# A change to a kernel

A Trainium2 kernel in raw Bass. Each change is traced through the code before it is run; then its result is given, and at the end why.

## The inputs

From the reference program:

~~~python
D_MODEL = 1024
BATCH = 1
SEQ = 512
DEPTH = 2
DEC_BATCH = 8
DEC_SEQ = 8
PAST_LEN = 1024
PAGE_SIZE = 128
HEAD_DIM = 64
SWA_WIDTH = D_MODEL // 2
N_Q_HEADS = SWA_WIDTH // HEAD_DIM
N_KV_HEADS = 2
Q_PER_KV = N_Q_HEADS // N_KV_HEADS
KV_WIDTH = N_KV_HEADS * HEAD_DIM
WINDOW = 128
ROPE_THETA = 500000.0
ROT_DIM = HEAD_DIM // 4
POOL_WINDOWS = (2, 4, 8, 16)
N_POOL_GROUPS = 4
POOL_WIDTH = D_MODEL // 4
POOL_GROUP = POOL_WIDTH // N_POOL_GROUPS
POOL_STATE = max(POOL_WINDOWS) - 1
N_MEM = 256
N_X_HEADS = 4
X_WIDTH = N_X_HEADS * HEAD_DIM
N_BRANCH = 3
IN_COLS = POOL_WIDTH + SWA_WIDTH + 2 * KV_WIDTH + X_WIDTH + N_BRANCH * D_MODEL
SPLITS = (POOL_WIDTH,
          POOL_WIDTH + SWA_WIDTH,
          POOL_WIDTH + SWA_WIDTH + KV_WIDTH,
          POOL_WIDTH + SWA_WIDTH + 2 * KV_WIDTH,
          POOL_WIDTH + SWA_WIDTH + 2 * KV_WIDTH + X_WIDTH)
D_FF = 256 * math.ceil(8 * D_MODEL / 3 / 256)
ALPHA = (2 * DEPTH) ** 0.25
BETA = (8 * DEPTH) ** -0.25
~~~

The reference program's inputs, by name, type and shape:

~~~text
x_prompt: float32 [1, 512, 1024]
x_sample: float32 [8, 8, 1024]
cache_swa_k: float32 [2, 8, 128, 2, 64]
cache_swa_v: float32 [2, 8, 128, 2, 64]
state_pool: float32 [2, 8, 15, 256]
cache_mem_k: float32 [2, 8, 256, 4, 64]
cache_mem_v: float32 [2, 8, 256, 4, 64]
mem_prompt: float32 [1, 256, 1024]
w_mem_k: float32 [2, 1024, 256]
w_mem_v: float32 [2, 1024, 256]
ffn1_w_gate: float32 [2, 1024, 2816]
ffn1_w_up: float32 [2, 1024, 2816]
ffn1_w_down: float32 [2, 2816, 1024]
ln1_g: float32 [2, 1024]
ln1_b: float32 [2, 1024]
w_in: float32 [2, 1024, 4352]
pool_mix: float32 [2, 4, 64, 64]
pool_scale: float32 [2, 256]
attn_sink: float32 [2, 8]
w_br_pool: float32 [2, 256, 1024]
w_br_swa: float32 [2, 512, 1024]
w_br_cross: float32 [2, 256, 1024]
w_o: float32 [2, 1024, 1024]
ln2_g: float32 [2, 1024]
ln2_b: float32 [2, 1024]
ffn2_w_gate: float32 [2, 1024, 2816]
ffn2_w_up: float32 [2, 1024, 2816]
ffn2_w_down: float32 [2, 2816, 1024]
ln3_g: float32 [2, 1024]
ln3_b: float32 [2, 1024]
~~~

## The kernel

This version passes the check below. Parts that the changes do not touch are left out, as marked.

~~~python
from contextlib import ExitStack
import concourse.bass as bass
from concourse import mybir
F32 = mybir.dt.float32
F32R = mybir.dt.float32r
ALU = mybir.AluOpType
ACT = mybir.ActivationFunctionType
AX = mybir.AxisListType
L = 2
P = 128
D = 1024
KC = D // P
# ... lines 13 to 39 left out
SEQ = []
# ... lines 41 to 43 left out
FU = len(SEQ)
PROD = 7 * FU
# ... lines 46 to 48 left out
def place(u, prod, first, late):
    if u == 0 and prod in first:
        return first.index(prod) + 1
    if prod in ("P4", "P3"):
        return 5 + 7 * u + ("P4", "P3").index(prod) + (1 if u + 1 in (FU, late) else 2)
    if prod == "P1":
        return 5 + 7 * (u - 1) + (3 if u == late else 1)
    return 5 + 7 * (u - 1) + 4 + ("P6", "P5", "P7", "P2").index(prod)
FIRST_RUN = ("P1", "P2", "P6", "P5", "P7")
FIRST_FILL = ("P1", "P6", "P5", "P7", "P2")
SLOT = {"P1": 0, "P6": 1, "P5": 2, "P7": 3, "P2": 4, "P4": 5, "P3": 6}
QUARTER = {"P1": 0, "P2": 1, "P4": 3}
SUM = {"P5": 0, "P6": 1, "P7": 2, "P3": 3}
FORM = {"P1": 0, "P2": 1, "P3": 2, "P5": 3, "P7": 4, "P6": 5, "P4": 6}
# ... lines 63 to 91 left out
def build(nc, wblk, wg, wd2, wd3, x0, mem0, cst_d, par_d, mks_d, mvs_d, kcs_d, vcs_d, sps_d,
          y_out, kT_out, v_out, poolp_out, pools_out, mk_out, mv_out, kc_out, vc_out):
    with ExitStack() as ctx:
# ... lines 95 to 120 left out
        hiA, loA = at("hiA", o_wa, [4 * 512], F32R), at("loA", o_wa + 8192, [4 * 512], F32R)
        rawA = at("rawA", o_wa + 16384, [2048])
        hiB, loB = at("hiB", o_wb, [3 * 512], F32R), at("loB", o_wb + 6144, [3 * 512], F32R)
        rawB = at("rawB", o_wb + 12288, [2048])
        sums = at("sums", o_wb + 20480, [4, 512])
        fraw = [rawA, rawB]
        raw = rawA[:, :].rearrange("p (s n) -> p s n", s=2)
        wh = hiA[:, :].rearrange("p (s n) -> p s n", s=2)
        wl = loA[:, :].rearrange("p (s n) -> p s n", s=2)
# ... lines 130 to 165 left out
        S = ctx.enter_context(nc.psum_tensor("S", [P, 2, 512], F32))
# ... lines 167 to 180 left out
        fraw_in = [sem("fraw_in0"), sem("fraw_in1")]
# ... lines 182 to 185 left out
        f_hi, f_lo, f_lo_p, f_sum = sem("f_hi"), sem("f_lo"), sem("f_lo_p"), sem("f_sum")
# ... lines 187 to 219 left out
        def done(fb, u, prod):
            if u < 0:
                return done(fb - 1, FU - 1, prod) if fb else 1
# ... lines 223 to 225 left out
        def lo_count(fb, u, prod):
            return 4 + (fb * FU + u) * 4 + ("P6", "P5", "P7", "P3").index(prod) + 1
        def lo_p_count(fb, u, prod):
            return 6 + (fb * FU + u) * 3 + ("P1", "P2", "P4").index(prod) + 1
        def unit_count(fb, u):
            return 2 + fb * FU + u + 1
# ... lines 232 to 237 left out
        def slot(parts, prod, n):
            s = SLOT[prod]
            return parts[s // 4][:, (s % 4) * 512:(s % 4) * 512 + n]
        def quarter(u, prod, n):
            return fraw[u % 2][:, QUARTER[prod] * n:QUARTER[prod] * n + n]
# ... lines 243 to 266 left out
                    return t[:, 0:1, :].rearrange("p a (b k) -> p a b k", b=2)
                return t[:, 0:512].rearrange("p (a b k) -> p a b k", a=1, b=2)
            if t is S:
                return t[:, :, :].rearrange("p a (b k) -> p a b k", b=2)
            return t[:, :].rearrange("p (a b k) -> p a b k", a=2, b=2)
        def out_parts(i):
            g = GROUPS[i]
            o = TP[:, 0, :]
            if g[0] == "swa":
                a = g[2] * HD
                return [(lambda y: y[a:a + HD, 2:6, g[1] * WIN:(g[1] + 1) * WIN],
                         o[a:a + HD, :].rearrange("p (g t) -> p g t", g=4))]
            if g[0] == "cross":
                return [(lambda y: y[:, 6:8, g[1] * WIN:(g[1] + 1) * WIN],
                         o[:, 0:256].rearrange("p (c t) -> p c t", c=2))]
            if g[0] == "swa_sample":
                return [(lambda y, kv=kv, gg=gg: y[kv * HD:(kv + 1) * HD, 2 + gg, T_PROMPT:T].rearrange("p (b t) -> p b t", b=8),
                         o.rearrange("p (b kv g t) -> p b kv g t", b=8, kv=2, g=4)[kv * HD:(kv + 1) * HD, :, kv, gg, :])
                        for kv in range(2) for gg in range(4)]
            return [(lambda y, c=c, h=h: y[h * HD:(h + 1) * HD, 6 + c, T_PROMPT:T].rearrange("p (b t) -> p b t", b=8),
                     o.rearrange("p (c b h t) -> p c b h t", c=2, b=8, h=4)[h * HD:(h + 1) * HD, c, :, 2 * c + h, :])
                    for c in range(2) for h in range(2)]
        def first_key(group):
            return WIN if group[0] == "swa" and group[1] == 0 else 0
        @block.sync
        def _(sp):
            def load_pair(qq):
                for s in range(2):
                    b = qq * 2 + s
                    if b >= 2:
                        sp.wait_ge(w_lo, b - 1)
                    sp.dma_start(raw[:, s, :], wblk[b]).then_inc(raw_in[s], 16)
            def load_unit(l, f, u):
                fb = l * 2 + f
                if u >= 2 or (f == 0 and l > 0):
                    before = (fb, u - 2) if u >= 2 else (fb - 1, FU + u - 2)
                    sp.wait_ge(f_lo_p, lo_p_count(*before, "P4"))
                elif u == 0:
                    sp.wait_ge(w_lo, 2 * (pq(l, PAIRS) if f else PAIR_MEM))
                elif f == 1:
                    sp.wait_ge(blk_done, 2 * pq(l, Q_WO))
                unit = SEQ[u]
                if unit[0] == "G":
                    src = wg[fb * FC + unit[1]]
                elif unit[1] == 0:
                    src = wd2[fb * 4 + unit[2]]
                else:
                    src = wd3[fb * 12 + (unit[1] - 1) * 4 + unit[2]]
                sp.dma_start(fraw[u % 2][:, 0:4 * P * pairs_of(unit)], src).then_inc(fraw_in[u % 2], 16)
            for s in range(2):
                sp.dma_start(mem[:, 4 * s:4 * s + 4, :], mem0[:, 4 * s:4 * s + 4, :]).then_inc(mem_in[s], 16)
                sp.dma_start(raw[:, s, :], wblk[s]).then_inc(raw_in[s], 16)
            load_pair(1)
            sp.dma_start(x[:, :, :], x0).then_inc(x_in, 16)
            load_pair(2)
            sp.dma_start(cst[:, :], cst_d).then_inc(cst_in, 16)
            load_pair(3)
            load_unit(0, 0, 1)
            load_unit(0, 0, 0)
            sp.dma_start(par[:, :], par_d[0]).then_inc(par_in, 16)
            sp.wait_ge(pair_free[1], PAIR_MEM + 1)
            sp.wait_ge(pair_free[0], PAIR_MEM + 1)
            for l in range(L):
                sp.dma_start(mk_out[l], mtmp[:, l, 0:2 * N_MEM]).then_inc(mem_out, 16)
                sp.dma_start(mv_out[l], mtmp[:, l, 2 * N_MEM:]).then_inc(mem_out, 16)
            for l in range(L):
                for u in range(2, FU):
                    load_unit(l, 0, u)
                    if u == 6 and l > 0:
                        sp.wait_ge(xf_full, xf_full_count(l - 1, 2, 1, KC - 1))
                        sp.dma_start(par[:, :], par_d[l]).then_inc(par_in, 16)
                    if u == 8:
                        src = kcs_d[l].rearrange("p (b k) -> p b k", b=DEC_B)[:, :, DEC_T:WIN]
                        sp.dma_start(kc_out[l], src).then_inc(stored, 16)
                        sp.dma_start(vc_out[l], vcs_d[l, DEC_T:WIN, :]).then_inc(stored, 16)
                sp.wait_ge(f_done, done(2 * l, SEQ.index(("G", FC - 1)), "P3"))
                sp.dma_start(kcs[:, :, :].rearrange("p b k -> p (b k)"), kcs_d[l]).then_inc(caches_in, 16)
                sp.dma_start(vcs[:, :, :].rearrange("p b k -> p (b k)"), vcs_d[l]).then_inc(caches_in, 16)
                sp.dma_start(mcs[:, :, :].rearrange("p c k -> p (c k)"), mks_d[l]).then_inc(caches_in, 16)
                with nc.allow_non_contiguous_dma(reason="15 columns per sequence"):
                    for c in range(2):
                        sp.dma_start(xps[:, c, :, 0:POOL_STATE], sps_d[l, :, c, :, :]).then_inc(state_in, 16)
                sp.wait_ge(f_lo_p, lo_p_count(2 * l, FU - 2, "P4"))
                load_pair(pq(l, 0))
                load_pair(pq(l, 1))
                sp.wait_ge(mem_out, 64)
                sp.wait_ge(blk_done, pq(l, 0) * 2 + 2)
                sp.dma_start(mk[:, :, :].rearrange("p c k -> p (c k)"), mk_out[l]).then_inc(memkv_in, 16)
                sp.dma_start(mv[:, :, :].rearrange("p c k -> p (c k)"), mv_out[l]).then_inc(memkv_in, 16)
                for i in range(2, 6):
                    load_pair(pq(l, i))
                sp.wait_ge(scores_done, l * NG + 2)
                sp.dma_start(mcs[:, :, :].rearrange("p c k -> p (c k)"), mvs_d[l]).then_inc(values_in, 16)
                for i in range(6, 10):
                    load_pair(pq(l, i))
                sp.wait_ge(rope_done, l * 5 + 5)
                sp.dma_start(kT_out[l], k[:, 3 * WIN:T]).then_inc(stored, 16)
                sp.wait_ge(t_free, t_count(l, "v") + 2)
                sp.dma_start(v_out[l, 0:P], v[:, 3, :]).then_inc(stored, 16)
                sp.dma_start(v_out[l, P:P + 64], v[0:64, 4, :]).then_inc(stored, 16)
                sp.wait_ge(pair_free[0], n_use(l, Q_IN + 4) + 2)
                sp.wait_ge(pair_free[1], n_use(l, Q_IN + 4) + 2)
                sp.wait_ge(state_in, l * 32 + 32)
                with nc.allow_non_contiguous_dma(reason="15 columns per sequence"):
                    for c in range(2):
                        sp.dma_start(poolp_out[l, :, c, :], xpp[:, c, T_PROMPT:XP_P]).then_inc(stored, 16)
                        sp.dma_start(pools_out[l, :, c, :, :], xps[:, c, :, DEC_T:XP_S]).then_inc(stored, 16)
                for i in range(10, PAIRS):
                    load_pair(pq(l, i))
                for u in range(FU):
                    load_unit(l, 1, u)
                if l + 1 < L:
                    load_unit(l + 1, 0, 0)
                    load_unit(l + 1, 0, 1)
            for h in range(2):
                sp.wait_ge(xf_full, xf_full_count(L - 1, 2, h, KC - 1))
                sp.dma_start(y_out[:, :, half(h)], x[:, :, half(h)]).then_inc(final_out, 16)
            sp.wait_ge(final_out, 32)
            sp.wait_ge(stored, (2 + 7) * L * 16)
        @block.scalar
        def _(act):
            act.sem_inc(pair_free[0], 1)
            act.sem_inc(pair_free[1], 1)
            act.sem_inc(s_free, 1)
            act.sem_inc(t_free, 1)
# ... lines 392 to 396 left out
            def fill(fb, u, prod):
# ... lines 398 to 402 left out
                elif fb:
                    act.wait_ge(f_done, done(fb - 1, FU - 1, prod))
                if prod in SUM:
                    act.wait_ge(f_sum, (fb * FU + u) * 4 + SUM[prod] + 1)
                    src = sums[:, SUM[prod], 0:n]
                else:
                    act.wait_ge(fraw_in[u % 2], (fb * (FU // 2) + u // 2 + 1) * 16)
                    src = quarter(u, prod, n)
                nc.scalar.activation(slot((hiA, hiB), prod, n), src, ACT.Copy).then_inc(f_hi, 1)
# ... lines 412 to 439 left out
            def ffn(l, f):
                fb = l * 2 + f
                prime(ACT.Silu)
                for u in range(FU + 1):
                    g = u < FU and SEQ[u][0] == "G"
                    old = 0 < u and SEQ[u - 1][0] == "G"
                    odd = old and SEQ[u - 1][1] % 2
                    def fill_next(prod):
                        if u + 1 < FU:
                            fill(fb, u + 1, prod)
                    def fill_rest():
                        if u < FU:
                            fill(fb, u, "P4")
                            fill(fb, u, "P3")
# ... lines 454 to 465 left out
                    if u == TAIL:
# ... lines 467 to 470 left out
                        for prod in ("P1", "P6", "P5", "P7", "P2"):
                            fill_next(prod)
                        continue
                    if g:
                        act.wait_ge(f_done, done(fb, u, "P1"))
                        act.wait_ge(ep_free, unit_count(fb, u - 1))
                        nc.scalar.activation(p1[:, :], al[u % 2], ACT.Copy).then_inc(al_act, 1)
                    fill_next("P1")
                    fill_rest()
                    silu_before()
                    if g:
                        act.wait_ge(f_done, done(fb, u, "P6"))
                        act.wait_ge(de_free, unit_count(fb, u - 1))
                        nc.scalar.activation(u2[:, :], al[u % 2], ACT.Copy).then_inc(al_act, 1)
                    fill_next("P6")
                    round_hidden(0)
                    fill_next("P5")
                    if g:
                        act.wait_ge(f_done, done(fb, u, "P7"))
# ... lines 490 to 492 left out
                    fill_next("P7")
# ... lines 494 to 496 left out
                    fill_next("P2")
            def layer_norm(l, n):
                nxt = 2 * l + n
                prime(ACT.Sqrt)
                for h in range(2):
                    for c in range(KC):
# ... lines 503 to 506 left out
                        if h == 0 and c == 3:
                            if n == 0:
                                act.wait_ge(f_done, done(2 * l, FU - 1, "P7"))
# ... lines 510 to 524 left out
            def norm_plain(l):
                for h in range(2):
                    for c in range(KC):
# ... lines 528 to 530 left out
                        if c in BY_POOL:
                            act.drain()
                            last = nc.scalar.activation(x[:, c, half(h)], x[:, c, half(h)], ACT.Identity, bias=b)
                        last.then_inc(x_hi, 1)
            def norm_forms(l, n):
                fb = 2 * l + n
                for h in range(2):
                    for c in range(KC):
# ... lines 539 to 544 left out
                        act.drain()
# ... lines 546 to 553 left out
            for l in range(L):
# ... lines 555 to 581 left out
                def softmax_exp(i):
# ... lines 583 to 591 left out
                    if kind in ("cross", "cross_sample"):
                        last.then_inc(s_free, 1)
                        act.drain().then_inc(exp_done, 1)
# ... lines 595 to 632 left out
                        gi = i - 2
                        act.wait_ge(blk_done, pq(l, Q_GATES) * 2 + gi + 1)
                        nc.scalar.activation(two(gates[:, gi * T:(gi + 1) * T]), halves(pair[gi % 2]), ACT.Tanh,
                                             scale=0.5).then_inc(pair_free[gi % 2], 1)
                        round_w(pq(l, Q_GATES + 1 + gi // 2), gi % 2)
                    out_hi(i)
                act.wait_ge(stored, (2 + 7) * (l + 1) * 16)
                for i in range(2):
                    for n, (what, mm) in enumerate(MERGE_STEPS):
                        qq = pq(l, Q_MERGE + n // 2) + i * 5
                        act.wait_ge(blk_done, qq * 2 + n % 2 + 1)
                        if what < 3:
                            m_old = i * 2 + (mm - 4)
                            act.wait_ge(merge_sum, l * 8 + i * 4 + (mm - 4) + 1)
                            nc.scalar.activation(two(gates[:, (m_old * 3 + what) * T:(m_old * 3 + what + 1) * T]), halves(pair[n % 2]),
                                                 ACT.Tanh, scale=0.5).then_inc(pair_free[n % 2], 1)
                            round_w(qq + 1, n % 2)
                        else:
                            round_w(qq + 1, n % 2)
                            act.wait_ge(merge_sum, l * 8 + i * 4 + merge_order(mm) + 1)
                            m = i * 2 + mm
                            nc.scalar.activation(mgh[:, m * T:(m + 1) * T], tmp[:, merge_order(mm) % 2, 0:T],
                                                 ACT.Copy).then_inc(merge_hi, 1)
                for i in range(3):
                    for s in range(2):
                        round_w(pq(l, Q_WO) + i + 1, s)
                layer_norm(l, 1)
                norm_forms(l, 1)
                ffn(l, 1)
                layer_norm(l, 2)
                norm_forms(l, 2)
        @block.vector
        def _(dve):
            dve.sem_inc(al_free, 2)
# ... lines 667 to 681 stand in the diff
                                        ALU.subtract).then_inc(xf_lo[0], 1)
            def rest_of_odd(fb, i):
                dve.wait_ge(xf_hi[1], fb * KP + i + 1)
                nc.vector.tensor_tensor(xtl[:, i, 2, :], x[:, 2 * i + 1, TH:T], xth[:, i, 2, :].bitcast(F32),
                                        ALU.subtract).then_inc(xf_lo[1], 1)
            def rest_of_forms(fb, i):
                dve.wait_ge(xf_hi[2], fb * KP + i + 1)
                nc.vector.tensor_tensor(xtl[:, i, 3:7, :], tf[:, i % 2, :, :], xth[:, i, 3:7, :].bitcast(F32),
                                        ALU.subtract).then_inc(xf_lo[2], 1)
            nc.vector.memset(eps[:, :], LN_EPS)
            nc.vector.memset(small[:, 60:62], 1.0).then_inc(small_set, 1)
            for s in range(2):
                cs = slice(4 * s, 4 * s + 4)
                dve.wait_ge(mem_hi, s + 1)
                nc.vector.tensor_tensor(meml[:, cs, :], mem[:, cs, :], memh[:, cs, :].bitcast(F32), ALU.subtract).then_inc(mem_ready, 1)
                rest_w(0, s)
            for i in range(1, PAIR_MEM):
                for s in range(2):
                    rest_w(i, s)
            for i in range(KP):
# ... lines 702 to 709 stand in the diff
                                               op0=ALU.mult, op1=ALU.add).then_inc(pair_free[s], 1)
                dve.drain()
                nc.vector.tensor_tensor(lnsum[:, :], lnsum[:, :], xm, ALU.add)
                dve.drain()
            def ffn(l, f):
                fb = l * 2 + f
                def onto_x(u, m, h, bank, first):
                    xm = x[:, 2 * SEQ[u][2] + m, half(h)]
                    if first and SEQ[u][1] == 0:
                        return nc.vector.scalar_tensor_tensor(out=xm, in0=xm, scalar=ALPHA, in1=bank,
                                                              op0=ALU.mult, op1=ALU.add)
                    dve.drain()
                    return nc.vector.tensor_tensor(xm, xm, bank, ALU.add)
                def into_sum(u, h, m):
                    if SEQ[u][1] != len(PARTS) - 1 or (SEQ[u][2], m) == (0, 0):
                        return
                    a = x[:, 0, half(h)] if SEQ[u][2] == 0 else lnsum[:, half(h)]
                    dve.drain()
                    nc.vector.tensor_tensor(lnsum[:, half(h)], a, x[:, 2 * SEQ[u][2] + m, half(h)], ALU.add)
                for u in range(FU + 1):
                    g = u < FU and SEQ[u][0] == "G"
                    d = u < FU and not g
                    g_old = 0 < u and SEQ[u - 1][0] == "G"
                    d_old = 0 < u and not g_old
                    odd = g_old and SEQ[u - 1][1] % 2
                    r, r_old = u % 2, (u - 1) % 2
                    def p1_of_down():
                        if d:
                            dve.wait_ge(f_done, done(fb, u, "P1"))
                            onto_x(u, 0, 0, al[r], True).then_inc(al_dve, 1)
                    def finish_before():
                        if g_old:
                            dve.wait_ge(f_done, done(fb, u - 1, "P4"))
                            dve.wait_ge(c11_silu, g_count(fb, u - 1))
                            nc.vector.scalar_tensor_tensor(out=hf[:, odd, :], in0=c11[:, :], scalar=0.5, in1=al[r_old],
                                                           op0=ALU.mult, op1=ALU.mult).then_inc(al_free, 1)
                            dve.wait_ge(f_done, done(fb, u - 1, "P3"))
                            nc.vector.tensor_tensor(c12[:, :], u2[:, :], de[r_old], ALU.add).then_inc(de_free, 1)
                        if d_old:
                            dve.wait_ge(f_done, done(fb, u - 1, "P4"))
                            onto_x(u - 1, 1, 0, al[r_old], True).then_inc(al_free, 1)
                            into_sum(u - 1, 0, 0)
                            into_sum(u - 1, 0, 1)
                            dve.wait_ge(f_done, done(fb, u - 1, "P3"))
                            onto_x(u - 1, 0, 1, de[r_old], False).then_inc(de_free, 1)
                            into_sum(u - 1, 1, 0)
                            into_sum(u - 1, 1, 1)
                    def hidden_second():
                        if g_old:
                            dve.wait_ge(c12_silu, g_count(fb, u - 1))
                            last = nc.vector.scalar_tensor_tensor(out=hf[:, 2 if odd else 7, :], in0=c12[:, :], scalar=0.5,
                                                                  in1=c22[:, :], op0=ALU.mult, op1=ALU.mult)
                            if odd:
                                last.then_inc(h_pair, 1)
                    def p6_of_down():
                        if d:
                            dve.wait_ge(f_done, done(fb, u, "P6"))
                            onto_x(u, 0, 1, al[r], True).then_inc(al_dve, 1)
                    def hidden_sums():
                        if odd:
                            dve.drain()
                            nc.vector.tensor_tensor(hf[:, 3, :], hf[:, 7, :], hf[:, 0, :], ALU.subtract)
                            nc.vector.tensor_tensor(hf[:, 4, :], hf[:, 2, :], hf[:, 7, :], ALU.subtract)
                            dve.drain()
                            nc.vector.tensor_tensor(hf[:, 5, :], hf[:, 2, :], hf[:, 3, :], ALU.subtract)
                            dve.drain()
                            nc.vector.tensor_tensor(hf[:, 6, :], hf[:, 1, :], hf[:, 5, :], ALU.subtract).then_inc(h_sums, 1)
                    def rest_of_hidden(group):
                        if odd:
                            n = SEQ[u - 1][1] // 2
                            forms = slice(3 * group, 3 + 4 * group)
                            dve.wait_ge(h_hi, h_count(fb, n, group))
                            nc.vector.tensor_tensor(htl[:, n % 3, forms, :], hf[:, forms, :],
# ... lines 783 to 789 stand in the diff
                            dve.wait_ge(f_done, done(fb, u, "P5"))
                            if g_old and not odd:
                                dve.drain()
                            nc.vector.tensor_tensor(c22[:, :], u3[:, :], de[r], ALU.add).then_inc(de_read, 1)
                        if d:
                            dve.wait_ge(f_done, done(fb, u, "P7"))
                            onto_x(u, 1, 1, al[r], True).then_inc(al_dve, 1)
                            onto_x(u, 1, 1, de[r], False).then_inc(de_read, 1)
                    if u == TAIL:
                        finish_before()
                        hidden_second()
# ... lines 801 to 826 stand in the diff
                        nc.vector.tensor_tensor(c11[:, :], p1[:, :], ep[r], ALU.add).then_inc(ep_free, 1)
# ... lines 828 to 833 stand in the diff
                    nc.vector.tensor_tensor(x[:, c, half(h)], x[:, c, half(h)], TP[:, h, 0:TH], ALU.subtract).then_inc(cent, 1)
            def reciprocal(h):
                nc.vector.reciprocal(lnstd[:, half(h)], lnstd[:, half(h)])
                dve.drain()
            def scale(n, h, c):
                g = par[:, P_LN + 16 * n + c:P_LN + 16 * n + c + 1]
                xc = x[:, c, half(h)]
                nc.vector.scalar_tensor_tensor(out=xc, in0=xc, scalar=g, in1=lnstd[:, half(h)],
                                               op0=ALU.mult, op1=ALU.mult).then_inc(normed, 1)
            def norm_plain(l):
                dve.drain().then_inc(sum_ready, 2)
                center(l, 0, 0)
                rest_w(pq(l, Q_IN), 0)
                center(l, 0, 1)
                dve.drain().then_inc(t_free, 1)
                rest_w(pq(l, Q_IN), 1)
                for h in range(2):
                    if h == 0:
                        dve.wait_ge(std_ready, l * 3 + 1)
                    else:
                        dve.wait_ge(s_free, s_count(l, "var0") + 2)
                    reciprocal(h)
                    for c in range(KC + 1):
                        if c < KC:
                            scale(0, h, c)
                        if c - 1 in BY_DVE:
                            b = par[:, P_LN + 8 + c - 1:P_LN + 8 + c]
                            dve.wait_ge(x_hi, x_hi_count(l, h, c - 1))
                            nc.vector.scalar_tensor_tensor(out=xl[:, c - 1, half(h)], in0=x[:, c - 1, half(h)], scalar=b,
                                                           in1=xh[:, c - 1, half(h)].bitcast(F32), op0=ALU.add,
                                                           op1=ALU.subtract).then_inc(x_lo, 1)
            def norm_forms(l, n):
                fb = 2 * l + n
                forms = fb < 2 * L
                if n == 1:
                    tail = [(6, 0), (7, 1)]
                    def residual(h):
                        for m, s in tail:
                            xm = x[:, m, half(h)]
                            last = nc.vector.scalar_tensor_tensor(out=xm, in0=xm, scalar=ALPHA, in1=pair[s][:, h, 0:TH],
                                                                  op0=ALU.mult, op1=ALU.add)
                            if h == 1:
                                last.then_inc(pair_free[s], 1)
                            dve.drain()
                            nc.vector.tensor_tensor(lnsum[:, half(h)], lnsum[:, half(h)], xm, ALU.add)
                        dve.drain().then_inc(sum_ready, 1)
                    dve.wait_ge(half_done, l + 1)
                    residual(0)
                    center(l, n, 0)
                    dve.wait_ge(blk_done, 2 * pq(l, PAIRS))
                    residual(1)
                    center(l, n, 1)
                else:
                    dve.drain().then_inc(sum_ready, 2)
                    center(l, n, 0)
# ... lines 889 to 896 stand in the diff
                    scale(n, 0, c)
                    if forms and c % 2 and c > 1:
                        rest_of_even(fb, c // 2 - 1)
                dve.wait_ge(s_free, s_count(l, f"var{n}") + 2)
                reciprocal(1)
                for c in range(KC):
                    scale(n, 1, c)
                    if forms and c % 2:
                        if c == 1:
                            rest_of_even(fb, KP - 1)
                        else:
                            rest_of_odd(fb, c // 2 - 1)
                        if c > 3:
                            rest_of_forms(fb, c // 2 - 2)
                if forms:
                    rest_of_odd(fb, KP - 1)
                    rest_of_forms(fb, KP - 2)
                    rest_of_forms(fb, KP - 1)
            for l in range(L):
                ffn(l, 0)
                dve.wait_ge(par_in, l * 16 + 16)
                norm_plain(l)
                nc.vector.tensor_scalar(par[:, P_SCALE:P_SCALE + 2], par[:, P_SCALE:P_SCALE + 2], 0.5, None, ALU.mult)
                nc.vector.tensor_scalar(small[:, 32:41], par[:, P_SINK:P_SINK + 9], -1.0, None, ALU.mult)
                nc.vector.memset(xpp[:, :, 0:POOL_STATE], 0.0)
                nc.vector.memset(qbd, 0.0)
                nc.vector.memset(xbd, 0.0)
                def rope(i):
                    dst = q[:, i, :] if i < 4 else k[:, :]
                    dve.drain()
                    dve.wait_ge(rot_done, l * 5 + i + 1)
                    nc.vector.tensor_tensor(dst, tmp[:, i % 2, 0:T], cst[:, C_COS:C_COS + T], ALU.mult)
                    nc.vector.tensor_tensor(two(prob[0][:, 0:T]), two(cst[:, C_SIN:C_SIN + T]), halves(S), ALU.mult).then_inc(s_free, 1)
                    dve.drain()
# ... lines 931 to 951 left out
                def softmax_max(i):
# ... lines 953 to 969 left out
                    if masked:
                        dve.drain()
# ... lines 972 to 975 left out
                    if masked:
                        dve.drain()
                        if kind == "swa":
                            kv = GROUPS[i][2]
                            nc.vector.tensor_tensor(small[:, 0:4], small[:, 0:4], small[:, 32 + 4 * kv:36 + 4 * kv], ALU.min)
                            dve.drain()
                            last = nc.vector.tensor_tensor(small[:, 4:8], small[:, 0:4],
                                                           par[:, P_SINK + 4 * kv:P_SINK + 4 * kv + 4], ALU.add)
                        else:
                            nc.vector.tensor_scalar(small[:, 0:4], small[:, 0:4], small[:, 40:41], None, ALU.min)
                            dve.drain()
                            last = nc.vector.tensor_scalar(small[:, 4:8], small[:, 0:4], par[:, P_SROW:P_SROW + 1], None, ALU.add)
                    last.then_inc(max_ready, 1)
                def softmax_div(i):
# ... lines 990 to 993 left out
                    if kind in ("swa", "swa_sample"):
                        nc.vector.tensor_tensor(small[:, 8:12], small[:, 8:12], small[:, 16:20], ALU.add)
                        dve.drain()
                    nc.vector.reciprocal(small[:, 20:20 + nj], small[:, 8:8 + nj])
                    dve.drain()
# ... lines 999 to 1005 left out
                def out_lo(i):
                    dve.wait_ge(y_hi, y_before(i) + 1)
                    for dst, src in out_parts(i):
                        last = nc.vector.tensor_tensor(dst(yl), src, dst(yh).bitcast(F32), ALU.subtract)
                    last.then_inc(t_free, 1)
                def pool_lo(c):
                    dve.wait_ge(y_hi, l * (NG + 2) + 4 + 2 * c + 1)
                    nc.vector.scalar_tensor_tensor(out=two(yl[:, c, :]), in0=halves(S), scalar=par[:, P_SCALE + c:P_SCALE + c + 1],
                                                   in1=two(yh[:, c, :]).bitcast(F32), op0=ALU.mult, op1=ALU.subtract).then_inc(s_free, 1)
# ... lines 1015 to 1026 left out
                for i in range(2):
                    for n, (what, mm) in enumerate(MERGE_STEPS):
                        qq = pq(l, Q_MERGE + n // 2) + i * 5
                        rest_w(qq + 1, n % 2)
                        if what == 3:
                            o = merge_order(mm)
                            m = i * 2 + mm
                            gslot = (i * 2 + mm % 4) * 3
                            acc = tmp[:, o % 2, 0:T]
                            dve.wait_ge(blk_done, qq * 2 + n % 2 + 1)
                            if mm >= 4:
                                for s in range(2):
                                    n_gate = max(k for k in range(s, n, 2) if MERGE_STEPS[k][1] == mm)
                                    dve.wait_ge(pair_free[s], n_use(l, Q_MERGE + n_gate // 2) + i * 5 + 2)
                            part = (acc, tmp[:, 2, 0:T], tmp[:, 3, 0:T])
                            sources = [(2, pair[n % 2], pair_free[n % 2]), (0, S, s_free), (1, TP, t_free)]
                            if n == len(MERGE_STEPS) - 1:
                                sources[0:2] = sources[1::-1]
                            for (b, ps, freed), out in zip(sources, part):
                                g = gates[:, (gslot + b) * T:(gslot + b + 1) * T]
                                nc.vector.scalar_tensor_tensor(out=two(out), in0=two(g), scalar=1.0, in1=halves(ps),
                                                               op0=ALU.add, op1=ALU.mult).then_inc(freed, 1)
                            dve.drain()
                            nc.vector.tensor_tensor(acc, acc, part[1], ALU.add)
                            dve.drain()
                            nc.vector.tensor_tensor(acc, acc, part[2], ALU.add).then_inc(merge_sum, 1)
                            dve.wait_ge(merge_hi, l * 8 + i * 4 + o + 1)
                            mt = slice(m * T, (m + 1) * T)
                            nc.vector.tensor_tensor(mgl[:, mt], acc, mgh[:, mt].bitcast(F32), ALU.subtract).then_inc(merge_ready, 1)
                nc.vector.memset(lnsum[:, :], 0.0)
                dve.drain()
                dve.wait_ge(x_full, x_full_count(l))
                for i in range(3):
                    for s in range(2):
                        qq = pq(l, Q_WO) + i
                        rest_w(qq + 1, s)
                        dve.wait_ge(blk_done, qq * 2 + s + 1)
                        add_residual(l, i * 2 + s, s)
                norm_forms(l, 1)
                ffn(l, 1)
# ... lines 1067 to 1073 stand in the diff
                        pool.wait_ge(x_hi, x_hi_count(l, h, c))
                        nc.gpsimd.tensor_tensor(xl[:, c, half(h)], x[:, c, half(h)], xh[:, c, half(h)].bitcast(F32),
                                                ALU.subtract).then_inc(x_lo_p, 1)
                for h in range(2):
                    for c in BY_DVE:
                        b = par[:, P_LN + 8 + c:P_LN + 8 + c + 1]
# ... lines 1080 to 1109 stand in the diff
                    b21, b22 = x[:, 2 * i + 1, 0:TH], x[:, 2 * i + 1, TH:T]
                    t1, t3, t2, t4 = (tf[:, i % 2, j, :] for j in range(4))
                    if fb == 0:
                        pool.wait_ge(x_in, 16)
                    else:
                        pool.wait_ge(xf_full, xf_full_count((fb - 1) // 2, (fb - 1) % 2 + 1, 1, 2 * i + 1))
                    if i >= 2:
                        pool.wait_ge(xf_lo[2], fb * KP + i - 1)
                    nc.gpsimd.tensor_tensor(t1, b12, b11, ALU.subtract)
                    nc.gpsimd.tensor_tensor(t3, b22, b12, ALU.subtract)
                    pool.drain()
                    nc.gpsimd.tensor_tensor(t2, b22, t1, ALU.subtract)
                    pool.drain()
                    nc.gpsimd.tensor_tensor(t4, b21, t2, ALU.subtract)
# ... lines 1124 to 1132 stand in the diff
                            tmp[:, t, XP_P:TMP].rearrange("p (b t) -> p b t", b=DEC_B))
                src = (xpp[:, c, :].unsqueeze(1), xps[:, c, :, :])
                w, reach = 1, 0
                out = []
                bufs = [view(t0), view(t1)]
                for step in range(2 if c == 0 else 4):
                    dst = bufs[step % 2]
                    reach += w
                    for d, s in zip(dst, src):
                        n = s.shape[-1]
                        nc.gpsimd.tensor_tensor(d[:, :, reach:n], s[:, :, reach:n], s[:, :, reach - w:n - w], ALU.add)
                    pool.drain()
                    w *= 2
                    src = dst
                return bufs
            forms(0)
            prepare(0, 0)
            pool.wait_ge(cst_in, 16)
            for l in range(L):
                ffn(2 * l)
                pool.wait_ge(par_in, l * 16 + 16)
                finish_norm(l)
                pool.wait_ge(rope_done, l * 5 + 5)
                pool.wait_ge(state_in, l * 32 + 32)
                for c in range(2):
                    pool.wait_ge(pair_free[c], n_use(l, Q_IN + 4) + 2)
                    bufs = windows(c, 2, 3)
                    dp = tmp[:, c, 0:T_PROMPT]
                    ds_ = tmp[:, c, T_PROMPT:T].rearrange("p (b t) -> p b t", b=DEC_B)
                    for h in range(2):
                        a = slice(h * 64, h * 64 + 64)
                        iv = cst[a, C_INVW + c:C_INVW + c + 1]
                        wp, ws = bufs[h]
                        nc.gpsimd.tensor_scalar(dp[a, :], wp[a, 0, POOL_STATE:XP_P], iv, 0.0, ALU.mult, ALU.add)
                        nc.gpsimd.tensor_scalar(ds_[a], ws[a, :, POOL_STATE:XP_S], iv, 0.0, ALU.mult, ALU.add)
                    pool.drain()
# ... lines 1169 to 1173 left out
                    pool.drain()
                    nc.gpsimd.tensor_tensor(dp, dp, xpp[:, c, POOL_STATE:XP_P], ALU.subtract)
                    nc.gpsimd.tensor_tensor(ds_, ds_, xps[:, c, :, POOL_STATE:XP_S], ALU.subtract)
                    pool.drain().then_inc(diff_ready, 1)
# ... lines 1178 to 1184 left out
        def _(pe):
            pe.sem_inc(f_done, 1)
# ... lines 1187 to 1270 left out
            def product(fb, u, prod):
                unit = SEQ[u]
                n, r = pairs_of(unit), u % 2
                if prod in SUM:
                    pe.wait_ge(f_lo, lo_count(fb, u, prod))
                else:
                    pe.wait_ge(f_lo_p, lo_p_count(fb, u, prod))
                read, count = (al_act, g_count(fb, u) * 3) if unit[0] == "G" else (al_dve, (d_count(fb, u) + 1) * 3)
                if prod == "P1":
                    pe.wait_ge(al_free, unit_count(fb, u - 2))
                elif prod == "P6":
                    pe.wait_ge(read, count - 2)
                elif prod == "P7":
                    pe.wait_ge(read, count - 1)
                elif prod == "P4":
                    pe.wait_ge(read, count)
                elif prod == "P5":
                    pe.wait_ge(de_free, unit_count(fb, u - 2))
                elif prod == "P3":
# ... lines 1290 to 1292 left out
                bank = (ep if prod == "P2" else de if prod in ("P5", "P3") else al)[r]
                form, group = FORM[prod], FORM[prod] // 3
                for i in range(n):
# ... lines 1296 to 1306 left out
                    wt_hi = slot((hiA, hiB), prod, n * P)[:, cols]
                    wt_lo = slot((loA, loB), prod, n * P)[:, cols]
                    start = i == 0 and prod in ("P1", "P5", "P2")
# ... lines 1310 to 1313 left out
            def ffn(fb):
                for prod in FIRST_RUN:
                    product(fb, 0, prod)
                for u in range(1, FU):
                    if u != TAIL:
                        product(fb, u, "P1")
                    product(fb, u - 1, "P4")
                    product(fb, u - 1, "P3")
                    if u == TAIL:
                        product(fb, u, "P1")
                    for prod in ("P6", "P5", "P7", "P2"):
                        product(fb, u, prod)
                product(fb, FU - 1, "P4")
                product(fb, FU - 1, "P3")
# ... lines 1328 to 1606 left out
    sp = a["state_pool"].reshape(L, DEC_B, POOL_STATE, 2, P)
# ... lines 1608 to 1651 left out
~~~

## The check

Each version is built for the chip and then run in the instruction-level simulator with its race detector on. The run must end, and the outputs must be finite and agree with the reference within bounds. A version can fail by a data race, a semaphore race, a deadlock, NaN or inf, wrong values, a read of memory that it has not written, or a refusal by the build. The simulator fills memory that was never written with NaN and refuses most reads of bytes that still belong to an earlier tile. The race detector takes semaphore waits and drains, with what follows from them, as order. Queue order serves between TensorE's matmuls and transposes, except in the row-tile case below; on another engine it does not order a compute instruction's write after an earlier compute instruction's read, whatever the distance. It also counts as data races, when nothing orders them, two engines on one PSUM bank and 32-partition quadrant, reads included; two matmuls from different row tiles of one tiling mode into one bank and quadrant; and two Pool instructions in which different Q7 cores both read or both write the same 16 partitions, the cores being counted from each operand's start partition. A wait on an engine's compute instruction covers its earlier compute instructions. Most reads of SBUF or PSUM bytes last written under another tensor's name are refused, padding included.

## Change 1, to the kernel above

~~~diff
--- before.py
+++ after.py
@@ -667,15 +667,15 @@
             dve.sem_inc(de_read, 2)
             dve.sem_inc(de_free, 2)
             dve.sem_inc(ep_free, 2)
-            dve.sem_inc(f_lo, 4)
+            dve.sem_inc(f_lo_p, 6)
             def rest_w(qq, s):
                 dve.wait_ge(w_hi, qq * 2 + s + 1)
                 nc.vector.tensor_tensor(wl[:, s, :], raw[:, s, :], wh[:, s, :].bitcast(F32), ALU.subtract).then_inc(w_lo, 1)
-            def rest_of_sum(fb, u, prod):
+            def rest_of_quarter(fb, u, prod):
                 n = pairs_of(SEQ[u]) * P
                 dve.wait_ge(f_hi, filled(fb, u, prod))
-                nc.vector.tensor_tensor(slot((loA, loB), prod, n), sums[:, SUM[prod], 0:n],
-                                        slot((hiA, hiB), prod, n).bitcast(F32), ALU.subtract).then_inc(f_lo, 1)
+                nc.vector.tensor_tensor(slot((loA, loB), prod, n), quarter(u, prod, n),
+                                        slot((hiA, hiB), prod, n).bitcast(F32), ALU.subtract).then_inc(f_lo_p, 1)
             def rest_of_even(fb, i):
                 dve.wait_ge(xf_hi[0], fb * KP + i + 1)
                 nc.vector.tensor_tensor(xtl[:, i, 0:2, :], x[:, 2 * i:2 * i + 2, 0:TH], xth[:, i, 0:2, :].bitcast(F32),
@@ -702,8 +702,8 @@
                 rest_of_even(0, i)
                 rest_of_odd(0, i)
                 rest_of_forms(0, i)
-            for prod in ("P6", "P5", "P7"):
-                rest_of_sum(0, 0, prod)
+            for prod in ("P1", "P2"):
+                rest_of_quarter(0, 0, prod)
             def add_residual(l, m, s):
                 xm = x[:, m, :]
                 nc.vector.scalar_tensor_tensor(out=two(xm), in0=two(xm), scalar=ALPHA, in1=halves(pair[s]),
@@ -783,7 +783,7 @@
                                                     hth[:, n % 3, forms, :].bitcast(F32), ALU.subtract).then_inc(h_lo, 1)
                     def rest_of_next(prod):
                         if u + 1 < FU:
-                            rest_of_sum(fb, u + 1, prod)
+                            rest_of_quarter(fb, u + 1, prod)
                     def p5_and_p7():
                         if g:
                             dve.wait_ge(al_act, g_count(fb, u) * 3)
@@ -801,26 +801,23 @@
                         hidden_sums()
                         rest_of_hidden(0)
                         rest_of_hidden(1)
-                        rest_of_sum(fb, u, "P3")
+                        rest_of_quarter(fb, u, "P4")
                         p1_of_down()
+                        rest_of_next("P1")
                         p6_of_down()
-                        rest_of_next("P6")
-                        rest_of_next("P5")
                         p5_and_p7()
                     else:
                         p1_of_down()
                         finish_before()
                         if u < FU:
-                            rest_of_sum(fb, u, "P3")
+                            rest_of_quarter(fb, u, "P4")
+                            rest_of_next("P1")
                         hidden_second()
                         p6_of_down()
                         hidden_sums()
-                        rest_of_next("P6")
                         rest_of_hidden(0)
-                        rest_of_next("P5")
                         p5_and_p7()
                         rest_of_hidden(1)
-                    rest_of_next("P7")
                     if g:
                         dve.wait_ge(f_done, done(fb, u, "P2"))
                         dve.wait_ge(al_act, g_count(fb, u) * 3 - 2)
@@ -828,6 +825,7 @@
                     if d:
                         dve.wait_ge(f_done, done(fb, u, "P2"))
                         onto_x(u, 0, 0, ep[r], False).then_inc(ep_free, 1)
+                    rest_of_next("P2")
             def center(l, n, h):
                 dve.wait_ge(mean_done, l * 6 + (2 * n + h + 1))
                 for c in range(KC):
@@ -889,8 +887,8 @@
                     center(l, n, 1)
                 dve.drain().then_inc(t_free, 1)
                 if forms:
-                    for prod in ("P6", "P5", "P7"):
-                        rest_of_sum(fb, 0, prod)
+                    for prod in ("P1", "P2"):
+                        rest_of_quarter(fb, 0, prod)
                 dve.wait_ge(std_ready, l * 3 + n + 1)
                 reciprocal(0)
                 for c in range(KC):
@@ -1067,7 +1065,7 @@
                 norm_forms(l, 2)
         @block.gpsimd
         def _(pool):
-            pool.sem_inc(f_lo_p, 6)
+            pool.sem_inc(f_lo, 4)
             def finish_norm(l):
                 for h in range(2):
                     for c in BY_POOL:
@@ -1080,30 +1078,27 @@
                         pool.wait_ge(*x_split(l, h, c))
                         nc.gpsimd.tensor_tensor(x[:, c, half(h)], x[:, c, half(h)], b.to_broadcast([P, TH]),
                                                 ALU.add).then_inc(x_full, 1)
-            def rest_of_quarter(fb, u, prod):
+            def rest_of_sum(fb, u, prod):
                 n = pairs_of(SEQ[u]) * P
                 pool.wait_ge(f_hi, filled(fb, u, prod))
-                nc.gpsimd.tensor_tensor(slot((loA, loB), prod, n), quarter(u, prod, n),
-                                        slot((hiA, hiB), prod, n).bitcast(F32), ALU.subtract).then_inc(f_lo_p, 1)
+                nc.gpsimd.tensor_tensor(slot((loA, loB), prod, n), sums[:, SUM[prod], 0:n],
+                                        slot((hiA, hiB), prod, n).bitcast(F32), ALU.subtract).then_inc(f_lo, 1)
             def prepare(fb, u):
                 n = pairs_of(SEQ[u]) * P
                 a11, a12, a21, a22 = (fraw[u % 2][:, i * n:(i + 1) * n] for i in range(4))
                 s1, s2, s3, s4 = (sums[:, i, 0:n] for i in range(4))
                 pool.wait_ge(fraw_in[u % 2], (fb * (FU // 2) + u // 2 + 1) * 16)
-                pool.wait_ge(f_lo, lo_count(fb, u - 1, "P5"))
                 if fb % 2 and u == 0:
                     pool.wait_ge(blk_done, 2 * pq(fb // 2, Q_WO))
+                pool.drain()
                 nc.gpsimd.tensor_tensor(s1, a21, a22, ALU.add).then_inc(f_sum, 1)
                 pool.drain()
-                pool.wait_ge(f_lo, lo_count(fb, u - 1, "P6"))
                 nc.gpsimd.tensor_tensor(s2, s1, a11, ALU.subtract).then_inc(f_sum, 1)
-                rest_of_quarter(fb, u, "P1")
-                pool.wait_ge(f_lo, lo_count(fb, u - 1, "P7"))
                 nc.gpsimd.tensor_tensor(s3, a11, a21, ALU.subtract).then_inc(f_sum, 1)
                 pool.drain()
-                pool.wait_ge(f_lo, lo_count(fb, u - 1, "P3"))
                 nc.gpsimd.tensor_tensor(s4, a12, s2, ALU.subtract).then_inc(f_sum, 1)
-                rest_of_quarter(fb, u, "P2")
+                for prod in ("P6", "P5", "P7"):
+                    rest_of_sum(fb, u, prod)
             def forms(fb):
                 for i in range(KP):
                     b11, b12 = x[:, 2 * i, 0:TH], x[:, 2 * i, TH:T]
@@ -1124,9 +1119,9 @@
                     pool.drain().then_inc(xf_sums, 1)
             def ffn(fb):
                 for u in range(1, FU):
-                    rest_of_quarter(fb, u - 1, "P4")
+                    rest_of_sum(fb, u - 1, "P3")
                     prepare(fb, u)
-                rest_of_quarter(fb, FU - 1, "P4")
+                rest_of_sum(fb, FU - 1, "P3")
             def windows(c, t0, t1):
                 def view(t):
                     return (tmp[:, t, 0:XP_P].unsqueeze(1),
~~~

### Trace

1. Hunks in order.
 - DVE primes `f_lo_p` by 6 instead of `f_lo` by 4.
 - `rest_of_sum` on DVE becomes `rest_of_quarter`: it reads `fraw`, writes `loA`/`loB` and increments `f_lo_p`.
 - DVE startup now does P1, P2 rather than P6, P5, P7.
 - `rest_of_next` calls the new function.
 - In DVE's `ffn`: P4(u) replaces P3(u), P1(u+1) follows it, P6/P5/P7 go, and P2(u+1) comes last.
 - `norm_forms` does P1, P2 of unit 0.
 - Pool primes `f_lo` by 4.
 - Pool gains `rest_of_sum`; `prepare` loses four `f_lo` waits, gains a drain before s1, and ends with the rests of P6, P5, P7.
 - Pool's `ffn` does P3 where it did P4.

2. Are the primes and counts consistent? `lo_p_count` is 6 + 3 per unit in order P1, P2, P4. DVE issues P1(0), P2(0); trip 0: P4(0), P1(1), P2(1); trip 1: P4(1), P1(2), P2(2). Values are 7, 8, 9, 10, 11, 12, matching. `lo_count` is 4 + 4 per unit in order P6, P5, P7, P3. Pool issues P6(0), P5(0), P7(0), then P3(0), P6(1) and so on: 5, 6, 7, 8, 9. At the last trip P3(FU-1) closes the unit on Pool and P4(FU-1) on DVE. Each semaphore has one incrementing engine in the printed lines, so a semaphore race does not show.

3. Operand legality: `tensor_tensor` subtract in SBUF is legal on both engines, and no PSUM operand moved to Pool. The fp32 view of `hi` is the one used before.

4. `sums` reuse without the four removed waits: does s1(u) overwrite `sums[0]` while a reader of unit u-1 remains? The readers are ACT's fill of P5(u-1) and Pool's own rest. Pool's rest waits `filled(fb, u, prod)`, which covers ACT's read, and the new `pool.drain()` covers Pool's. For s4, `rest_of_sum(fb, u - 1, "P3")` precedes `prepare(fb, u)`, so the same pair serves. s2 and s4 each come after a drain that follows what they read. These removals are closed by the added drain.

5. Do the rests at the end of `prepare` see finished sums? P6 reads s2 and P5 reads s1; P7 reads s3. All three were issued before the drain that precedes s4. P3 reads s4, and its `f_hi` wait follows ACT's wait for `f_sum` 4 of that unit. The `lo` slots: `f_hi` for the same slot follows ACT's visible `done` wait for earlier use at a phase start; the in-phase branch is in lines 398 to 402, left out.

6. DVE's new read of `quarter`: the data arrives by DMA. ACT's fill waits `fraw_in` before filling, and DVE waits for that fill, so the arrival is ordered.

7. Now the opposite end of `fraw`'s life. SP's `load_unit(l, f, u)` for u >= 2 waits only `sp.wait_ge(f_lo_p, lo_p_count(*before, "P4"))` with `before = (fb, u - 2)`, then overwrites `fraw[u % 2]`. Who reads that buffer for unit u-2? ACT's fills of P1, P2, P4; the rests of those; and Pool's s1 to s4 through `a11, a12, a21, a22`. Before the change the P4 rest was a Pool instruction issued after `prepare(fb, u-2)`, so one wait covered all Pool reads. Now it is a DVE instruction. Does it still imply that s4 has read `a12`?

8. Follow unit 0 of fb 0, with SP's `load_unit(0, 0, 2)`. It needs `f_lo_p >= lo_p_count(0, 0, "P4")` = 9. DVE reaches 9 in trip 0: `p1_of_down` and `finish_before` do nothing (unit 0 has no predecessor and is a G unit, since the first G units precede the down units), then `rest_of_quarter(fb, 0, "P4")` waits `f_hi` at the P4 fill. ACT fills P4 in `fill_rest`, and P3 after it: `fill(fb, u, "P4")`, then `fill(fb, u, "P3")`.

9. What had ACT waited for by then? Its fills of P6, P5, P7 wait `f_sum` up to `SUM["P7"] + 1` = 3, which is s3. The fourth increment, s4, is awaited by the fill of P3, index 3 in `SUM`, one instruction too late. P4 is not in `SUM`, so it waits `fraw_in` only. s4 reads a12, which is quarter 1, after s3 and a drain.

10. Could another chain cover s4(0)? Pool's `f_lo` increment for P6(0) comes after s4, and PE waits it before P6(0). ACT, however, waits only `done(fb, 0, "P1")` before `fill_rest`, and FIRST_RUN places P1 before P6. `ep_free` at `unit_count(fb, -1)` is met by the prime. DVE's earlier rests are P1 and P2, whose fills wait at most for s3. SP's earlier waits, `pair_free` for the memory pairs, concern the block matmuls printed before the unit products; nothing printed there waits on `f_lo`. No printed line orders s4's read before the DMA's write of `fraw[0]`.

11. Is it also open later? For a G predecessor, `finish_before` waits `c11_silu`; if its increment is in `silu_before`, which comes after `fill_rest`, ACT has passed P3's fill and s4 is covered. That body is among lines 454 to 465, left out. For a down unit after a down unit, `finish_before` waits only `done(fb, u - 1, "P4")` and `"P3"`. PE's P3(u-1) needs Pool's P3(u-1), which precedes `prepare(fb, u)`, so s4(u) is uncovered there too, and `load_unit` of u+2 has the same hole. The finding does not hang on the unseen lines.

12. Deadlock: ACT's trip u fills P1(u+1), P4(u), P3(u), then P6, P5, P7, P2 of u+1. DVE asks P4(u), P1(u+1), P2(u+1); Pool asks P3(u), then P6, P5, P7 of u+1, with s1 to s4 issued before those rests. No cycle appears. At TAIL, DVE takes P4 before `p1_of_down`, agreeing with PE's order of P4, P3, P1. For later phases the place of Pool's `prepare(fb, 0)` and ACT's first fills is left out, so that remains unconfirmed.

13. Weighing: the arithmetic and the values look unchanged, and in time s4 would normally finish long before the reload, so wrong numbers are unlikely. The race detector goes by waits and drains, and SP's DMA into `fraw` has none after Pool's s4. The forecast is a data race between `load_unit` and `s4 = a12 - s2`, first met at unit 2 of the first phase. A deadlock in the unseen phase starts ranks below it.

Verdict before the run: it fails with a data race (chance of passing: 8 in 100).

### Result

The version failed with a data race.

~~~text
RaceCondition: Single-core race (core 0)
WRITE(rawA_59) without proper synchronization with prior op READ(rawA_59) which is Pool instruction #25, but this WRITE is only synchronized with Pool instructions through #24. The current op is SDMA packets on HWDGE queue of SP (qSPDynamicHW) engines 0,1,2,3,4,5,6,7,8,9,10,11,12,13,14,15 (#19 on engine 0).
Prior Instruction I-12165 :  PL TensorTensor out=[dt.float32@sums_63_set+1536:[[2048, 128], [1, 512]]] in=[dt.float32@rawA_59_set+512:[[2048, 128], [1, 512]], dt.float32@sums_63_set+512:[[2048, 128], [1, 512]]] op=AluOpType.subtract  update:S[f_sum]++1
Current Instruction I-129 :  SP DMACopy wait:S[f_lo_p]>=9 out=[dt.float32@rawA_59_set:[[2048, 128], [1, 2048]]] in=[dt.float32@in_wg_set+524288:[[2048, 128], [1, 2048]]] queue=qSPDynamicHW mode=Copy oob_is_err=True cce_op=AluOpType.bypass single_packet=False ant_dge_precooked=True  update:S[fraw_in0]+=16
~~~

## Trying a fix

Steps 7 to 10 found it: Pool #25 is `s4 = a12 - s2` of unit 0, reading `rawA` at 512; SP's reload of unit 2 waits only `f_lo_p>=9`, ordered through #24. `load_pair(pq(l, 0))` overwrites `rawA` behind the same insufficient wait on unit `FU - 2`. Both need that unit's fourth `f_sum`.

~~~diff
--- before.py
+++ after.py
@@ -302,4 +302,5 @@
                     before = (fb, u - 2) if u >= 2 else (fb - 1, FU + u - 2)
                     sp.wait_ge(f_lo_p, lo_p_count(*before, "P4"))
+                    sp.wait_ge(f_sum, (before[0] * FU + before[1]) * 4 + 4)
                 elif u == 0:
                     sp.wait_ge(w_lo, 2 * (pq(l, PAIRS) if f else PAIR_MEM))
@@ -348,4 +349,5 @@
                         sp.dma_start(xps[:, c, :, 0:POOL_STATE], sps_d[l, :, c, :, :]).then_inc(state_in, 16)
                 sp.wait_ge(f_lo_p, lo_p_count(2 * l, FU - 2, "P4"))
+                sp.wait_ge(f_sum, (2 * l * FU + FU - 2) * 4 + 4)
                 load_pair(pq(l, 0))
                 load_pair(pq(l, 1))
~~~

The fourth `f_sum` increment belongs to s4, so waiting for it covers all four Pool reads, while `f_lo_p` still covers ACT and DVE. Pool increments `f_sum` four times per unit, and s4 of the old unit needs nothing from the new load, so no cycle arises. The main risk is a second fault in the unseen phase starts, where DVE now waits for the P2 fill before `reciprocal(0)`. A pass is more likely than not. Chance of passing: 77 in 100.

The patched version passed the check.

The pass confirms that the added `f_sum` waits give the order SP lacked; the patched version was not run on a chip. They cure the fault and keep the move of the rests. SP gives up issuing these loads before Pool's last sum of the old unit, an overlap the change had opened. The wait before `load_pair(pq(l, 0))` rests on the code, as no run tested it alone.

## Why change 1 failed

The check takes waits and drains as order, and a wait on an engine's compute instruction covers that engine's earlier compute instructions and what the engine had waited for by then, and here no more. Before the change the P4 rest was a Pool instruction issued after `prepare`, so SP's one wait on it covered Pool's reads of the buffer as well. On a chip nothing orders the pair either: the Trainium skill's architecture overview says that engines are independent and unsynchronised access is a real hazard.

The trace in hindsight. Steps 8 to 10 decided it, and the message confirms the pair and the value. Step 10 calls the block matmuls printed, but PE's lines 1187 to 1270 are left out, so that clause rests on unseen code; it also passes over SP's earlier `w_lo` waits. The message shows that neither covers s4.

Step 11 saw later reloads by `load_unit`, but the trace missed `load_pair(pq(l, 0))`, whose wait for the last readers of `rawA` was P4 of unit FU-2 alone. Step 8's order of G and down units rests on the left-out filling of `SEQ`, though the message's source `in_wg` confirms a G unit at unit 2. Step 11's `c11_silu` cover and step 12's phase starts rest on left-out lines. Step 12 also matches the wrong units at TAIL: DVE's P4 rest there is of unit TAIL, while the P4 and P3 that PE runs before P1 are of the unit before; what agrees with PE's order is `finish_before` ahead of `p1_of_down`. Step 13's remark that s4 would finish in time is a guess that no run tested. The patched version ends, so no deadlock of the kind that step 12 left open shows there; the `f_lo` waits removed from `prepare` stay removed and it passes, as step 4 argued, although its list of readers of `sums[0]` leaves out s2 of the old unit, which the same drain covers.

To carry over. When work that increments a semaphore moves to another engine, list every wait on that semaphore, and for each buffer that a wait guards check which accesses by the old engine the wait used to cover and whether the new chain still reaches the last of them.
